# Start-up rework: early PE warm-up, reordered initial loads and angle reduction, moved modulation steps, and new stage order in the sliding-window attention pipeline

A Trainium2 kernel in raw Bass, reviewed for correctness before it was run.

## The reference

~~~python
import jax, jax.numpy as jnp
from jax import lax
import numpy as np
D_MODEL = 1024
BATCH = 1
SEQ = 512
DEPTH = 2
HEAD_DIM = 64
N_Q_A = 16
N_KV_A = 2
GROUP_A = N_Q_A // N_KV_A
WINDOW = 128
BLOCK = 128
N_H_B = 16
ROT_DIM = HEAD_DIM // 4
ROPE_THETA = 500000.0
D_FF = -(-8 * D_MODEL // (3 * 256)) * 256
N_MIXERS = 2
N_A = (DEPTH + 1) // 2
N_B = DEPTH // 2
QKV_A = (N_Q_A + 2 * N_KV_A) * HEAD_DIM
QKV_B = 3 * N_H_B * HEAD_DIM
EPS = 1e-6
def rmsnorm(x, gain):
    xf = x.astype(jnp.float32)
    y = xf * lax.rsqrt(jnp.mean(xf * xf, axis=-1, keepdims=True) + EPS)
    return (y * gain.astype(jnp.float32)).astype(x.dtype)
def partial_rope(x, positions):
    half = ROT_DIM // 2
    inv_freq = jnp.power(jnp.float32(ROPE_THETA), -jnp.arange(half, dtype=jnp.float32) * 2.0 / ROT_DIM)
    ang = positions.astype(jnp.float32)[:, :, None, None] * inv_freq
    cos, sin = jnp.cos(ang), jnp.sin(ang)
    xr = x[..., :ROT_DIM].astype(jnp.float32)
    x1, x2 = xr[..., :half], xr[..., half:]
    rot = jnp.concatenate([x1 * cos - x2 * sin, x2 * cos + x1 * sin], axis=-1).astype(x.dtype)
    return jnp.concatenate([rot, x[..., ROT_DIM:]], axis=-1)
def sliding_window_sink_attention(h, positions, w_qkv, q_gain, k_gain, sinks, w_o):
    B, S, _ = h.shape
    qkv = h @ w_qkv
    q, k, v = jnp.split(qkv, [N_Q_A * HEAD_DIM, (N_Q_A + N_KV_A) * HEAD_DIM], axis=-1)
    q = q.reshape(B, S, N_Q_A, HEAD_DIM)
    k = k.reshape(B, S, N_KV_A, HEAD_DIM)
    v = v.reshape(B, S, N_KV_A, HEAD_DIM)
    q = partial_rope(rmsnorm(q, q_gain), positions)
    k = partial_rope(rmsnorm(k, k_gain), positions)
    q = q.reshape(B, S, N_KV_A, GROUP_A, HEAD_DIM)
    pad = jnp.zeros((B, BLOCK, N_KV_A, HEAD_DIM), k.dtype)
    kp = jnp.concatenate([pad, k], axis=1)
    vp = jnp.concatenate([pad, v], axis=1)
    scale = HEAD_DIM ** -0.5
    q_idx = jnp.arange(BLOCK)[:, None] + BLOCK
    k_idx = jnp.arange(2 * BLOCK)[None, :]
    rel = q_idx - k_idx
    band = (rel >= 0) & (rel < WINDOW)
    sink_logit = sinks.astype(jnp.float32).reshape(1, N_KV_A, GROUP_A, 1, 1)
    def block_fn(i):
        start = i * BLOCK
        qb = lax.dynamic_slice_in_dim(q, start, BLOCK, axis=1)
        kb = lax.dynamic_slice_in_dim(kp, start, 2 * BLOCK, axis=1)
        vb = lax.dynamic_slice_in_dim(vp, start, 2 * BLOCK, axis=1)
        s = jnp.einsum('bqkgd,bskd->bkgqs', qb, kb).astype(jnp.float32) * scale
        valid = band & (start - BLOCK + k_idx >= 0)
        s = jnp.where(valid, s, -jnp.inf)
        sink_col = jnp.broadcast_to(sink_logit, s.shape[:-1] + (1,))
        p = jax.nn.softmax(jnp.concatenate([s, sink_col], axis=-1), axis=-1)[..., :-1]
        o = jnp.einsum('bkgqs,bskd->bqkgd', p.astype(vb.dtype), vb)
        return o.reshape(B, BLOCK, N_Q_A * HEAD_DIM)
    out = lax.map(block_fn, jnp.arange(S // BLOCK))
    out = jnp.moveaxis(out, 0, 1).reshape(B, S, N_Q_A * HEAD_DIM)
    return out @ w_o
def stick_breaking_attention(h, w_qkv, w_o):
    B, S, _ = h.shape
    qkv = h @ w_qkv
    q, k, v = jnp.split(qkv, 3, axis=-1)
    q = q.reshape(B, S, N_H_B, HEAD_DIM)
    k = k.reshape(B, S, N_H_B, HEAD_DIM)
    v = v.reshape(B, S, N_H_B, HEAD_DIM)
    scale = HEAD_DIM ** -0.5
    k_idx = jnp.arange(S)[None, :]
    def block_fn(i):
        start = i * BLOCK
        qb = lax.dynamic_slice_in_dim(q, start, BLOCK, axis=1)
        z = jnp.einsum('bqhd,bshd->bhqs', qb, k).astype(jnp.float32) * scale
        t_idx = start + jnp.arange(BLOCK)[:, None]
        strict = k_idx < t_idx
        log_beta = jax.nn.log_sigmoid(z)
        log_one_minus = jnp.where(strict, jax.nn.log_sigmoid(-z), 0.0)
        rc = lax.cumsum(log_one_minus, axis=3, reverse=True)
        after = jnp.pad(rc[..., 1:], ((0, 0), (0, 0), (0, 0), (0, 1)))
        a = jnp.where(strict, jnp.exp(log_beta + after), 0.0)
        o = jnp.einsum('bhqs,bshd->bqhd', a.astype(v.dtype), v)
        return o.reshape(B, BLOCK, N_H_B * HEAD_DIM)
    out = lax.map(block_fn, jnp.arange(S // BLOCK))
    out = jnp.moveaxis(out, 0, 1).reshape(B, S, N_H_B * HEAD_DIM)
    return out @ w_o
def swiglu(h, w_gate, w_up, w_down):
    return (jax.nn.silu(h @ w_gate) * (h @ w_up)) @ w_down
def first_inputs(seed: int = 0) -> dict:
    key = jax.random.key(seed)
    ks = jax.random.split(key, 20)
    f32 = jnp.float32
    nrm = lambda k, shape, s: jax.random.normal(k, shape, f32) * s
    x = jax.random.normal(ks[0], (BATCH, SEQ, D_MODEL), f32)
    c = jax.random.normal(ks[1], (BATCH, D_MODEL), f32)
    offset = jax.random.randint(ks[2], (BATCH, 1), 0, 4096, dtype=jnp.int32)
    positions = offset + jnp.arange(SEQ, dtype=jnp.int32)[None, :]
    return {
        'x': x,
        'c': c,
        'positions': positions,
        'ada_w': nrm(ks[3], (DEPTH, D_MODEL, 6 * D_MODEL), 0.5 * D_MODEL ** -0.5),
        'ada_b': nrm(ks[4], (DEPTH, 6 * D_MODEL), 0.01),
        'norm1_g': 1.0 + nrm(ks[5], (DEPTH, D_MODEL), 0.05),
        'norm2_g': 1.0 + nrm(ks[6], (DEPTH, D_MODEL), 0.05),
        'wqkv_a': nrm(ks[7], (N_A, D_MODEL, QKV_A), D_MODEL ** -0.5),
        'q_norm_a': 1.0 + nrm(ks[8], (N_A, HEAD_DIM), 0.05),
        'k_norm_a': 1.0 + nrm(ks[9], (N_A, HEAD_DIM), 0.05),
        'sinks_a': nrm(ks[10], (N_A, N_Q_A), 1.0),
        'wo_a': nrm(ks[11], (N_A, N_Q_A * HEAD_DIM, D_MODEL), (N_Q_A * HEAD_DIM) ** -0.5),
        'wqkv_b': nrm(ks[12], (N_B, D_MODEL, QKV_B), D_MODEL ** -0.5),
        'wo_b': nrm(ks[13], (N_B, N_H_B * HEAD_DIM, D_MODEL), (N_H_B * HEAD_DIM) ** -0.5),
        'w_gate': nrm(ks[14], (DEPTH, D_MODEL, D_FF), D_MODEL ** -0.5),
        'w_up': nrm(ks[15], (DEPTH, D_MODEL, D_FF), D_MODEL ** -0.5),
        'w_down': nrm(ks[16], (DEPTH, D_FF, D_MODEL), D_FF ** -0.5),
    }
def first_block(x, c, positions, ada_w, ada_b, norm1_g, norm2_g, wqkv_a, q_norm_a, k_norm_a,
              sinks_a, wo_a, wqkv_b, wo_b, w_gate, w_up, w_down):
    cond = jax.nn.silu(c)
    for i in range(DEPTH):
        mod = (cond @ ada_w[i] + ada_b[i])[:, None, :]
        sh1, sc1, g1, sh2, sc2, g2 = jnp.split(mod, 6, axis=-1)
        h = rmsnorm(x, norm1_g[i]) * (1.0 + sc1) + sh1
        j = i // N_MIXERS
        if i % N_MIXERS == 0:
            y = sliding_window_sink_attention(h, positions, wqkv_a[j], q_norm_a[j], k_norm_a[j],
                                              sinks_a[j], wo_a[j])
        else:
            y = stick_breaking_attention(h, wqkv_b[j], wo_b[j])
        x = x + g1 * y
        h = rmsnorm(x, norm2_g[i]) * (1.0 + sc2) + sh2
        x = x + g2 * swiglu(h, w_gate[i], w_up[i], w_down[i])
    return x
DEPTH_2 = 1
D_CONV = D_MODEL
CONV_A_WIDTH = 3
EXPAND = 2
D_INNER = EXPAND * D_MODEL
N_HEADS = D_INNER // HEAD_DIM
N_GROUPS = 4
D_STATE = 128
SSD_CONV_WIDTH = 4
CHUNK = 128
D_XBC = D_INNER + 2 * N_GROUPS * D_STATE
D_FF_2 = 2816
FFN_CONV_WIDTH = 3
N_IN = 2 * D_MODEL + 3 * D_CONV + D_INNER + D_XBC + N_HEADS
EPS_2 = 1e-5
DT_MIN = 1e-3
DT_MAX = 1e-1
def rmsnorm_2(x, w):
    xf = x.astype(jnp.float32)
    y = xf * lax.rsqrt(jnp.mean(xf * xf, axis=-1, keepdims=True) + EPS_2)
    return (y * w.astype(jnp.float32)).astype(x.dtype)
def causal_dwconv(x, w):
    k, c = w.shape
    return lax.conv_general_dilated(
        x, w[:, None, :].astype(x.dtype), window_strides=(1,), padding=[(k - 1, 0)],
        dimension_numbers=("NWC", "WIO", "NWC"), feature_group_count=c)
def ssd_chunked_scan(xh, dt, a, bmat, cmat):
    b, s, h, p = xh.shape
    g, n = bmat.shape[-2:]
    j = h // g
    c = s // CHUNK
    x_ = (xh.astype(jnp.float32) * dt[..., None]).reshape(b, c, CHUNK, g, j, p)
    log_a = jnp.moveaxis((dt * a).reshape(b, c, CHUNK, g, j), 2, -1)
    bc = bmat.astype(jnp.float32).reshape(b, c, CHUNK, g, n)
    cc = cmat.astype(jnp.float32).reshape(b, c, CHUNK, g, n)
    a_cum = jnp.cumsum(log_a, axis=-1)
    causal = jnp.tril(jnp.ones((CHUNK, CHUNK), dtype=bool))
    seg = a_cum[..., :, None] - a_cum[..., None, :]
    decay_in = jnp.exp(jnp.where(causal, seg, -jnp.inf))
    cb = jnp.einsum("bclgn,bcsgn->bcgls", cc, bc)
    y_diag = jnp.einsum("bcgjls,bcsgjp->bclgjp", cb[:, :, :, None] * decay_in, x_)
    decay_to_end = jnp.exp(a_cum[..., -1:] - a_cum)
    states = jnp.einsum("bclgn,bcgjl,bclgjp->bcgjpn", bc, decay_to_end, x_)
    chunk_decay = jnp.exp(a_cum[..., -1])
    def step(carry, inp):
        st, dec = inp
        return carry * dec[..., None, None] + st, carry
    init = jnp.zeros((b, g, j, p, n), jnp.float32)
    _, prev = lax.scan(step, init, (jnp.moveaxis(states, 1, 0), jnp.moveaxis(chunk_decay, 1, 0)))
    prev = jnp.moveaxis(prev, 0, 1)
    y_off = jnp.einsum("bclgn,bcgjpn,bcgjl->bclgjp", cc, prev, jnp.exp(a_cum))
    return (y_diag + y_off).reshape(b, s, h, p)
def gated_group_rmsnorm(y, z, w):
    bsz, s, d = y.shape
    yf = (y.astype(jnp.float32) * jax.nn.silu(z.astype(jnp.float32))).reshape(bsz, s, N_GROUPS, d // N_GROUPS)
    yf = yf * lax.rsqrt(jnp.mean(yf * yf, axis=-1, keepdims=True) + EPS_2)
    return (yf.reshape(bsz, s, d) * w.astype(jnp.float32)).astype(y.dtype)
def hybrid_mixer(u, w_in, conv_a_w, w_a_out, ssd_conv_w, ssd_conv_b, dt_bias, a_log,
                 d_skip, ssd_norm_w, w_s_out, w_o):
    bsz, s, _ = u.shape
    proj = u @ w_in
    sizes = [D_MODEL, D_MODEL, D_CONV, D_CONV, D_CONV, D_INNER, D_XBC, N_HEADS]
    offsets = np.cumsum(sizes)[:-1].tolist()
    gate_a, gate_s, b_a, c_a, v_a, z, xbc, dt_raw = jnp.split(proj, offsets, axis=-1)
    y_a = (b_a * causal_dwconv(c_a * v_a, conv_a_w)) @ w_a_out
    xbc = jax.nn.silu(causal_dwconv(xbc, ssd_conv_w) + ssd_conv_b)
    xs, bs, cs = jnp.split(xbc, [D_INNER, D_INNER + N_GROUPS * D_STATE], axis=-1)
    xh = xs.reshape(bsz, s, N_HEADS, HEAD_DIM)
    dt = jax.nn.softplus(dt_raw.astype(jnp.float32) + dt_bias.astype(jnp.float32))
    a = -jnp.exp(a_log.astype(jnp.float32))
    y = ssd_chunked_scan(xh, dt, a,
                         bs.reshape(bsz, s, N_GROUPS, D_STATE),
                         cs.reshape(bsz, s, N_GROUPS, D_STATE))
    y = y + d_skip.astype(jnp.float32)[:, None] * xh.astype(jnp.float32)
    y = y.reshape(bsz, s, D_INNER).astype(u.dtype)
    y_s = gated_group_rmsnorm(y, z, ssd_norm_w) @ w_s_out
    merged = jax.nn.sigmoid(gate_a) * y_a + jax.nn.sigmoid(gate_s) * y_s
    return merged @ w_o
def conv_gated_mlp(v, w_up, ffn_conv_w, ffn_conv_b, w_down):
    hv = v @ w_up
    h1, h3 = jnp.split(hv, 2, axis=-1)
    h1 = causal_dwconv(h1, ffn_conv_w) + ffn_conv_b
    return (jax.nn.silu(h1) * h3) @ w_down
def second_inputs(seed: int = 0) -> dict:
    key = jax.random.key(seed)
    ks = jax.random.split(key, 24)
    f32 = jnp.float32
    def nrm(k, shape, scale):
        return jax.random.normal(k, shape, f32) * scale
    dt0 = jnp.exp(jax.random.uniform(ks[9], (DEPTH_2, N_HEADS), f32)
                  * (np.log(DT_MAX) - np.log(DT_MIN)) + np.log(DT_MIN))
    dt_bias = dt0 + jnp.log(-jnp.expm1(-dt0))
    return {
        "x": nrm(ks[0], (BATCH, SEQ, D_MODEL), 1.0),
        "norm_mix_w": 1.0 + nrm(ks[1], (DEPTH_2, D_MODEL), 0.02),
        "w_in": nrm(ks[2], (DEPTH_2, D_MODEL, N_IN), D_MODEL ** -0.5),
        "conv_a_w": nrm(ks[3], (DEPTH_2, CONV_A_WIDTH, D_CONV), CONV_A_WIDTH ** -0.5),
        "w_a_out": nrm(ks[4], (DEPTH_2, D_CONV, D_MODEL), D_CONV ** -0.5),
        "ssd_conv_w": nrm(ks[5], (DEPTH_2, SSD_CONV_WIDTH, D_XBC), SSD_CONV_WIDTH ** -0.5),
        "ssd_conv_b": nrm(ks[6], (DEPTH_2, D_XBC), 0.02),
        "dt_bias": dt_bias,
        "a_log": jnp.log(jax.random.uniform(ks[7], (DEPTH_2, N_HEADS), f32, 1.0, 16.0)),
        "d_skip": 1.0 + nrm(ks[8], (DEPTH_2, N_HEADS), 0.02),
        "ssd_norm_w": 1.0 + nrm(ks[10], (DEPTH_2, D_INNER), 0.02),
        "w_s_out": nrm(ks[11], (DEPTH_2, D_INNER, D_MODEL), D_INNER ** -0.5),
        "w_o": nrm(ks[12], (DEPTH_2, D_MODEL, D_MODEL), D_MODEL ** -0.5),
        "norm_ffn_w": 1.0 + nrm(ks[13], (DEPTH_2, D_MODEL), 0.02),
        "w_up": nrm(ks[14], (DEPTH_2, D_MODEL, 2 * D_FF_2), D_MODEL ** -0.5),
        "ffn_conv_w": nrm(ks[15], (DEPTH_2, FFN_CONV_WIDTH, D_FF_2), FFN_CONV_WIDTH ** -0.5),
        "ffn_conv_b": nrm(ks[16], (DEPTH_2, D_FF_2), 0.02),
        "w_down": nrm(ks[17], (DEPTH_2, D_FF_2, D_MODEL), D_FF_2 ** -0.5),
        "final_norm_w": 1.0 + nrm(ks[18], (D_MODEL,), 0.02),
    }
def second_block(x, norm_mix_w, w_in, conv_a_w, w_a_out, ssd_conv_w, ssd_conv_b, dt_bias,
              a_log, d_skip, ssd_norm_w, w_s_out, w_o, norm_ffn_w, w_up, ffn_conv_w,
              ffn_conv_b, w_down, final_norm_w):
    h = x
    for l in range(DEPTH_2):
        u = rmsnorm_2(h, norm_mix_w[l])
        h = h + hybrid_mixer(u, w_in[l], conv_a_w[l], w_a_out[l], ssd_conv_w[l], ssd_conv_b[l],
                             dt_bias[l], a_log[l], d_skip[l], ssd_norm_w[l], w_s_out[l], w_o[l])
        v = rmsnorm_2(h, norm_ffn_w[l])
        h = h + conv_gated_mlp(v, w_up[l], ffn_conv_w[l], ffn_conv_b[l], w_down[l])
    return rmsnorm_2(h, final_norm_w)
def setup_inputs(seed=0):
    out = dict(first_inputs(seed))
    for name, value in second_inputs(seed + 1).items():
        if name != "x":
            out[name + "_2"] = value
    return out
def reference(
    x, c, positions, ada_w, ada_b, norm1_g, norm2_g, wqkv_a, q_norm_a, k_norm_a, sinks_a, wo_a,
    wqkv_b, wo_b, w_gate, w_up, w_down, norm_mix_w_2, w_in_2, conv_a_w_2, w_a_out_2,
    ssd_conv_w_2, ssd_conv_b_2, dt_bias_2, a_log_2, d_skip_2, ssd_norm_w_2, w_s_out_2, w_o_2,
    norm_ffn_w_2, w_up_2, ffn_conv_w_2, ffn_conv_b_2, w_down_2, final_norm_w_2,
):
    x = first_block(
        x, c, positions, ada_w, ada_b, norm1_g, norm2_g, wqkv_a, q_norm_a, k_norm_a, sinks_a,
        wo_a, wqkv_b, wo_b, w_gate, w_up, w_down,
    )
    return second_block(
        x, norm_mix_w_2, w_in_2, conv_a_w_2, w_a_out_2, ssd_conv_w_2, ssd_conv_b_2, dt_bias_2,
        a_log_2, d_skip_2, ssd_norm_w_2, w_s_out_2, w_o_2, norm_ffn_w_2, w_up_2, ffn_conv_w_2,
        ffn_conv_b_2, w_down_2, final_norm_w_2,
    )
_drawn_inputs = setup_inputs
def setup_inputs(seed=0):
    import zlib
    import numpy as np
    out = dict(_drawn_inputs(seed))
    spreads = {}
    factors = {'ada_b': 2.677,
     'norm1_g': 3.039,
     'q_norm_a': 8.0,
     'k_norm_a': 8.0,
     'sinks_a': 6.577,
     'norm_mix_w_2': 2.67,
     'ssd_conv_b_2': 16.14,
     'd_skip_2': 200.0,
     'ssd_norm_w_2': 115.284,
     'norm_ffn_w_2': 19.622,
     'ffn_conv_b_2': 27.287,
     'final_norm_w_2': 21.705}
    for name, (base, spread) in spreads.items():
        noise = np.random.default_rng([zlib.crc32(name.encode()), seed]).standard_normal(out[name].shape)
        drawn = base * np.exp(spread * noise) if base else spread * noise
        out[name] = __import__('jax').numpy.asarray(drawn.astype(out[name].dtype))
    for name, factor in factors.items():
        out[name] = (out[name] * factor).astype(out[name].dtype)
    return out
~~~

## The kernel before

This version passed the check below.

Parts that the change does not touch are left out, as marked.

~~~python
from collections import deque
from contextlib import ExitStack
from typing import NamedTuple
import numpy as np
import concourse.bass as bass
from concourse import mybir
F = mybir.dt.float32
R = mybir.dt.float32r
I32 = mybir.dt.int32
ACT = mybir.ActivationFunctionType
ALU = mybir.AluOpType
P = 128
S = 512
D = 1024
KD = D // P
DFF = 2816
KF = DFF // P
HALF = 12
UNITS = 360
NRAW = 3
NW = 3
NSLOT = 39
NADA = 6
NCOL = 760
LOWER = 3
PAIR = 3.6
SSD_EVERY = 2.5
SSD_LEAD = 4
UNNORMED = (4, 5)
NEG = -1.0e30
EPS1 = 1e-6
EPS2 = 1e-5
MODS = [(0, 1), (0, 0), (0, 2), (0, 3), (0, 4), (0, 5)] + [(1, j) for j in range(6)]
# ... lines 34 to 39 left out
CONST, NCONST = spans([
# ... lines 41 to 43 left out
VEC, NVEC = spans([
# ... lines 45 to 48 left out
def constants():
# ... lines 50 to 72 left out
    put("invf", np.tile(inv, 4)[None, :])
# ... lines 74 to 85 left out
class Score:
# ... lines 87 to 116 left out
    def gemm(self, src, K, outs, order="k", rows=P, evac=None, then=None, hold=False, frees=False):
        M = range(len(outs))
# ... lines 119 to 133 left out
    def rows(self, src, half):
        for k in range(KD):
            u, b = [self.block("qkv_b", k, 2 * D + S * half + P * j) for j in range(4)][0]
            for t in range(4):
# ... lines 138 to 143 left out
                yield 1
def run(gen):
    for _ in gen:
        pass
def woven(main, side, every, lead=0, rest=True):
    n, left = -lead, True
    for _ in main:
# ... lines 151 to 156 left out
    if rest:
        run(side)
def some(gen, n):
    for _ in range(n):
        if next(gen, None) is None:
            return
        yield 1
def score():
# ... lines 165 to 171 left out
    def mods():
        for j in range(2, 12):
            for k in range(KD):
                if k == 3 and j in (3, 6):
                    column_sums(j - 1)
                tick("fma", 8 * j + k)
                yield 1
            if j == 7:
                column_sums(6, 7)
                yield 1
    def stats(sid, d, last):
        tick("sq", sid, d, last)
    def rstd(sid):
        tick("total", sid)
        tick("scaled", sid)
        tick("pow", sid)
    def norm(n, sums=()):
        first, second = sums or (None, None)
        tick("modsum", first) if sums else tick("warm", 1)
        rstd(n)
        if sums:
            tick("modrows", first)
            tick("modsum", second)
            tick("modrows", second)
        else:
            tick("warm", 1)
        tick("spread", n)
        if sums:
            tick("modturn", first)
            tick("modturn", second)
        else:
            tick("warm", 1)
        for k in range(KD):
            tick("norm", n, k)
            if k == 2 and s.kept:
                s.cut(s.kept.pop())
        for js in sums:
            tick("modadd", js)
    def h(n):
        return lambda k: ("h", n, k)
    def squares_of(n):
        def then(tile):
# ... lines 214 to 218 left out
    def unnormed_first(n, outs):
        m = len(outs)
        tiles = []
        k = 0
        for i, _ in enumerate(gemm(lambda k: ("r", n, k), KD, outs, evac=tiles.append, frees=True)):
            if i == 8:
                rstd(n)
            if i == 14:
                tick("spread", n)
                tick("factor", n)
            if i >= 15 and i >= m * (k + 1) + 1:
                tick("norm", n, k)
                k += 1
        for k in range(k, KD):
            tick("norm", n, k)
        for i, tile in enumerate(tiles):
            s.soon(1 + 4 * i, "rescale", n, tile)
            s.soon(2 + 4 * i, "evac", tile)
    mod = mods()
    def some_mods(n):
        yield from some(mod, n)
    def quarter_rows(q, ks=range(KD)):
        for k in ks:
            tick("pre", q, k)
        if 7 in ks:
            tick("rows", q)
    def quarter_norm(q):
        tick("premod", q)
        for k in (2 * q, 2 * q + 1):
            tick("norm", 0, k)
    for d in range(KD):
        stats(0, d, d == KD - 1)
    tick("angles")
    rstd(0)
    s.cut(0, 0)
    quarter_rows(0, range(6))
    tick("spread", 0)
    quarter_rows(0, range(6, 8))
    quarter_norm(0)
    s.cut(1, 0)
    s.cut(2, 0)
    tick("sines")
    done = set()
    def queries():
        flying = []
        def advance():
            for stage in (1, 2, 0, 3):
                for it in flying:
                    if it[0] == stage:
                        tick(("scores", "exps", "turned", "values")[stage], *it[1])
                        done.add((stage, *it[1]))
            yield 1
            for it in flying[:]:
                it[0] += 1
                if it[0] == 4:
                    flying.remove(it)
        for t in range(8):
            for pair in range(2):
                flying.append([0, (t, pair)])
                yield from advance()
                next(mod)
                if pair == 0 and t < 7:
                    assert t + 1 in evacuated
                    tick("query", t + 1)
        while flying:
            yield from advance()
    evacuated = set()
    def qkv_done(tile):
        tick("evac", tile)
        evacuated.add(tile[1])
    def group(order, *ts):
        return gemm(h(0), KD, [("qkv_a", P * t, ("qkv", t)) for t in ts], order, evac=qkv_done)
    first = group([(k, m) for k in range(4) for m in range(6)] + [(k, m) for k in range(4, KD) for m in range(3)] +
                  [(k, m) for m in range(3, 6) for k in range(4, KD)], 8, 9, 0, 1, 2, 3)
    for q, n in ((1, 6), (2, 7), (3, 1)):
        run(some(first, n))
        quarter_rows(q)
        run(some(first, 1))
        quarter_norm(q)
        if q == 2:
            run(woven(some(first, 6), some_mods(3), 2))
    run(some(first, 2))
    tick("tables")
    run(woven(some(first, 11), some_mods(3), 3))
    tick("kstat")
    tick("krope")
    tick("query", 0)
    run(some(first, 3))
    tick("kspread")
    tick("vturn")
    run(some(first, 3))
    def rest():
        yield from first
        yield from group("m", 4, 5, 6, 7)
    side = queries()
    run(woven(rest(), side, PAIR, 1 - PAIR, rest=False))
    def project(src, K, mat, rp, n, beside=None):
        def outs(d):
            return [(mat, P * i, ("res", rp, i)) for i in range(d, d + 4)]
        first = gemm(src, K, outs(0), then=squares_of(n))
        if beside is not None:
            run(woven(some(first, 4 * (K - 1)), *beside))
        run(first)
        run(gemm(src, K, outs(4), "m", then=squares_of(n), hold=n not in UNNORMED))
    def project_first(ahead):
        def squares(tile):
            stats(1, tile[2], tile[2] == KD - 1)
        K = KD - 1
        order = [(k, m) for k in range(K) for m in range(4)] + [(k, 4) for k in range(K)] + [(K, m) for m in range(5)]
        order += [(k, m) for m in range(5, 8) for k in range(KD)]
        steps = gemm(lambda k: ("oa", k), KD, [("wo_a", P * i, ("res", 0, i)) for i in range(8)], order, then=squares, hold=True)
        def as_ready():
            for k in range(K):
                while (3, k, 1) not in done:
                    next(ahead, None)
                yield from some(steps, 4)
            yield from some(steps, K)
        run(woven(as_ready(), ahead, PAIR))
        run(woven(some(steps, 8), some_mods(2), 3))
        column_sums(3, 4)
        run(steps)
    def ffn(l, n):
        mats = (f"gate{l}", f"up{l}", 0) if l < 2 else ("up", "up", DFF)
        for part, (f0, f1) in enumerate(((0, HALF), (HALF, KF))):
            def grow():
                for f in range(f0, f1, 2):
# ... lines 345 to 349 left out
                    else:
                        yield from gemm(h(n), KD, outs)
            run(woven(grow(), some_mods(200 if part else 30), 6) if l == 0 else grow())
            rp = (1, 4, 7)[l] + part
            def squares(tile):
                if part:
                    squares_of(n + 1)(tile)
            def fall():
                for d0, order in ((0, "k"), (4, "m" if part else "k")):
                    yield from gemm(lambda k: ("f", l, f0 + k), f1 - f0,
                                    [(f"down{l}{part}", P * d, ("res", rp, d)) for d in range(d0, d0 + 4)], order, then=squares,
                                    hold=part and d0 == 4 and n + 1 not in UNNORMED)
            run(woven(fall(), some_mods(200 if part else 16), 6) if l == 0 else fall())
    project_first(side)
    norm(1)
    ffn(0, 1)
    assert next(mod, None) is None
    norm(2, ((8, 9), (10, 11)))
    def qk(t):
        return gemm(h(2), KD, [("qkv_b", P * t, ("q", t)), ("qkv_b", D + P * t, ("k", t))])
    fly = []
    def sticks(t, last=False):
# ... lines 372 to 384 left out
        while last and fly:
            advance()
            yield 2
    run(s.rows(h(2), 0))
    run(qk(0))
    for t in range(1, 8):
# ... lines 391 to 535 left out
def program(nc, ctx, io, ticks):
    def signal(name, by=1):
        return Signal(ctx.enter_context(nc.semaphore(name)), by)
# ... lines 539 to 554 left out
    sums_dram = nc.dram_tensor("sums", (32, S), F, kind="Internal").ap()
    ya_dram = nc.dram_tensor("ya", (KD, P, S), F, kind="Internal").ap()
# ... lines 557 to 563 left out
    X = alloc("X", [P, KD, S])
# ... lines 565 to 585 left out
    psum = [ctx.enter_context(nc.psum_tensor(f"pb{i}", [P, S], F))[:, :] for i in range(8)]
# ... lines 587 to 617 left out
    SQ = [slot(i) for i in (1, 2, 3)]
    TN = [slot(i) for i in (4, 5, 6)]
# ... lines 620 to 627 left out
    QSQ = [slot(i) for i in (0, 1, 2, 3, 39)]
    QG = [slot(i) for i in (13, 14, 15, 17, 40)]
    QR = [slot(i) for i in (18, 19, 20)]
    qt = slot(21)
    SM = [slot(i) for i in (4, 5, 6, 10, 41, 42)]
    PT = [slot(i) for i in (16, 22, 8, 45)]
    OT = [slot(i) for i in (43, 44)]
    SG = [slot(i) for i in (7, 8, 9, 10, 11, 12)]
    U3 = [slot(i) for i in (13, 14, 15)]
    KQ = [slot(i) for i in (12, 13, 14, 15, 16, 17)]
    VALS = [slot(i) for i in (18, 19, 20, 21, 22, 23, 24, 25)]
    RS = [slot(i) for i in (26, 27, 28, 29)]
    AB = [slot(i) for i in (7, 8, 9, 10, 11, 30)]
    PS = [slot(i) for i in (31, 32)]
    AT = [slot(i) for i in (33, 34, 35, 36)]
    CC = [slot(i) for i in (9, 10)]
    CT = [slot(i) for i in (11, 12)]
    SPILL = [slot(i) for i in (17, 18, 19, 20)]
# ... lines 646 to 648 left out
    ROW = [slot(i) for i in (7, 8)]
    XS = [[slot(9 + 4 * s + j) for j in range(4)] for s in range(3)]
    Bt = slot(21)
    Ct = [slot(22), slot(23)]
    XD = [slot(i) for i in (24, 25, 26, 27)]
    CB, Bn = slot(28), slot(39)
    old = CONST["perm"][0]
    STMP = [slot(40), stmp1[:, :], cst[:, old:old + S]]
    ST = [slot(i) for i in (30, 31, 32)]
    SGM = [slot(i) for i in (33, 34, 35, 41, 42, 43)]
    EX = [slot(i) for i in (36, 37, 38, 44, 45, 46)]
    U2 = [slot(i) for i in (29, 6)]
    ZT = [slot(3), C("late")]
    FACTOR = slot(30)
    YA = [slot(i) for i in (13, 14, 15, 16, 24, 25, 26, 27)]
    SIG = [slot(i) for i in (28, 30, 31, 32, 21, 22, 23, 33)]
# ... lines 665 to 684 left out
    LASTX = {0: None}
# ... lines 686 to 699 left out
    def tensor(e):
# ... lines 701 to 710 left out
        EV_ACT = {"qkv", "gate", "vr", "q", "k", "c", "spill", "ga", "gs", "z", "x"}
# ... lines 712 to 751 left out
        def modsum(js):
            b = take(("mod", js))
            for n, j in enumerate(js):
                w.wait_ge(v_mod, ("fma", 8 * j + 7))
                for half in range(2):
                    g = 64 * n + 32 * half
                    i = e.matmul(b[g:g + 32, :], C("one").to_broadcast([P, 32]), modacc[j][:, S * half:S * half + S], start=True, stop=True,
                                 skip_group_check=True)
            i.then_inc(*t_mod.up(*js))
            give(("mod", js), a_att, ("modrows", js))
        def modturn(js):
# ... lines 763 to 765 left out
            for d in range(4):
                i = e.transpose(b[:, P * d:P * d + 64 * len(js)], sums_at(js)[n, quarter(d)], ident[n, n])
            i.then_inc(*t_mod.up(("columns", js)))
            give(("columns", js), v_mod, ("add", js[-1]))
        def pre(q, k):
# ... lines 771 to 773 left out
            g = slice(32 * (k % 4), 32 * (k % 4) + 32)
            i = e.matmul(b[g, :], condp[:, 32 * k:32 * k + 32], early_part(q, k), start=k < 4, stop=k >= 4, skip_group_check=True)
            if k == 7:
                i.then_inc(*t_mod.up(("pre", q)))
        def premod(q):
            b = bank(("pre", q))
            w.wait_ge(d_in, "vec")
            w.wait_ge(a_att, ("rows", q))
            for d in (2, 3, 0, 1):
                i = e.matmul(b[:, d:d + 1], modrow[q % 2][:, quarter(d)], C("one"), start=True, stop=True, skip_group_check=True)
            i.then_inc(*t_mod.up(("premod", q)))
            give(("pre", q), v_mod, ("quarter", q))
        def total(sid):
            b = take(("stat", sid))
            w.wait_ge(d_in, "vec")
            n = nstat(sid)
            w.wait_ge(v_norm if sid == 0 else p_sum, (sid, n - 1))
            for c in range(4):
                i = e.matmul(b[:, c:c + 1], acc[:, quarter(c)], C("one"), start=c == 0, stop=sid in UNNORMED, skip_group_check=True)
            if sid in UNNORMED:
                i.then_inc(*t_norm.up(("total", sid)))
                give(("stat", sid), v_norm, ("scaled", sid))
                return
            w.wait_ge(a_sq, (sid, n))
            for c in range(4):
                i = e.matmul(b[:, c:c + 1], sq_of(sid, n)[:, quarter(c)], C("one"), start=False, stop=True, skip_group_check=True)
            i.then_inc(*t_norm.up(("total", sid)))
            give(("stat", sid), v_norm, ("scaled", sid))
        def warm(n):
            b = take("warm")
            for _ in range(n):
                e.matmul(b, ident, cst[:, 0:S], start=True, stop=True)
            give("warm", None, None)
        def spread(sid):
            r = stat[sid][1]
            b = take(("rstd", sid))
            w.wait_ge(p_pow, sid)
            for c in range(4):
                i = e.matmul(b[:, quarter(c)], r[:, c:c + 1].to_broadcast([P, P]), ident, start=True, stop=True)
            i.then_inc(*t_norm.up(("spread", sid)))
            if sid in UNNORMED:
                give(("rstd", sid), a_sq, ("factor", sid))
            elif not isinstance(sid, int):
                give(("rstd", sid), v_norm, ("gnorm", sid[1], 3))
        def norm(n, k):
            if k == 7 and n not in UNNORMED:
                give(("rstd", n), v_norm, ("norm", n, 7))
        def head_stats(t):
            b = take(("qstat", t))
            w.wait_ge(a_att, ("sq", t))
            for c in range(4):
                i = e.matmul(b[:, 2 * c:2 * c + 2], QSQ[qn(t) % 5][:, quarter(c)], C("heads"), start=c == 0, stop=True, skip_group_check=True)
            i.then_inc(*t_att.up(("qstat", t)))
            give(("qstat", t), v_att, ("qstat", t))
        def turn_halves(t):
            b = take(("rope", t))
            w.wait_ge(d_late, "in")
            w.wait_ge(a_ev, ("qkv", qn(t) + 7 if t == "k" else t) if t != "k" else ("qkv", 8))
            e.matmul(b, C("perm"), QG[qn(t) % 5], start=True, stop=True).then_inc(*t_att.up(("rope", t)))
            give(("rope", t), v_att, ("rope2", t))
        def tables():
            w.wait_ge(a_att, "sin")
            for name, src in (("cos", cosN), ("sin", sinN)):
                b = take((name, "table"))
                for c in range(4):
                    i = e.transpose(b[:, quarter(c)], src[:, quarter(c)], ident)
                i.then_inc(*t_att.up(name))
                give((name, "table"), a_att, name + "T")
        def kspread():
# ... lines 843 to 845 left out
            for i in range(8):
                c, g = divmod(i, 2)
                m = e.matmul(b[halfp(g), quarter(c)], r[:, i:i + 1].to_broadcast([P, 64]), ident, start=True, stop=True)
            m.then_inc(*t_att.up("kspread"))
            give("kspread", v_att, "kr")
        def vturn():
            b = take("vturn")
            w.wait_ge(a_ev, ("qkv", 9))
            for c in range(4):
                i = e.transpose(b[:, quarter(c)], vraw[:, quarter(c)], ident)
            i.then_inc(*t_att.up("vturn"))
            give("vturn", a_att, "vn")
        def query(t):
            head_stats(t)
            turn_halves(t)
        def scores(t, pair):
# ... lines 862 to 865 left out
            for i in (2 * pair, 2 * pair + 1):
                lo = first_key(i)
                for h in range(2):
                    p = halfp(h)
                    m = e.matmul(b[h][:, 256 * (i % 2) + lo:256 * (i % 2) + 256], q[p, quarter(i)], kr[p, i * P - P + lo:(i + 1) * P],
                                 start=True, stop=True)
            m.then_inc(*t_att.up(("s", t, pair)))
            for h in range(2):
                give(("s", t, pair, h), v_att, ("max", t, 2 * pair + 1, h))
        def turned(t, pair):
            for i in (2 * pair, 2 * pair + 1):
# ... lines 877 to 879 left out
                for h in range(2):
                    for c in range(first_key(i) // P, 2):
                        sl = slice(256 * h + P * c, 256 * h + P * c + P)
                        m = e.transpose(b[:, sl], sm[:, sl], ident)
                m.then_inc(*t_att.up(("p", t, i)))
                give(("p", t, i), a_att, ("p", t, i))
        def values(t, pair):
            for i in (2 * pair, 2 * pair + 1):
                first = first_key(i) // P
                pT = PT[(4 * t + i) % 4]
                o = take(("o", t)) if i == 0 else bank(("o", t))
# ... lines 891 to 908 left out
        def start(t, i):
# ... lines 910 to 914 left out
            for h in range(2):
                p = halfp(h)
                e.matmul(b[h][:, 0:wd], q[p, quarter(i)], k[p, 0:wd], start=True, stop=True).then_inc(*t_stick.up(("z", t, i, h)))
            for h in range(2):
                give(("z", t, i, h), a_stick, ("b", t, i, h))
# ... lines 920 to 966 left out
        def dtsum():
            b = take(("dt",))
            w.wait_ge(v_ssd, "dtp")
            e.matmul(b[0:32, :], C("fold"), dtp, start=True, stop=True).then_inc(*t_mm.up(("tile", ("dt",))))
        def xrow(g, c):
            b = take(("xrow", g, c))
# ... lines 973 to 991 left out
        def state(g, c):
            b = take(("state", g, c))
            w.wait_ge(a_ssd, ("bn", g))
            w.wait_ge(p_ssd, ("st", g, c))
            e.matmul(b, Bn[:, quarter(c)], STMP[c], start=True, stop=True).then_inc(*t_ssd.up(("state", g, c)))
            give(("state", g, c), v_ssd, ("state", g, c))
        def output(g, j):
# ... lines 999 to 1043 left out
    def scalar(e):
        w = Waits(e)
        def cut(u):
# ... lines 1047 to 1049 left out
            e.activation(whi[:, u % NW, :], raw[:, u % NRAW, :], ACT.Copy).then_inc(*a_cut.up(u))
        def sq(sid, d, last):
            if sid == 0:
                w.wait_ge(d_x[d], "in")
# ... lines 1054 to 1068 left out
        def factor(n):
            w.wait_ge(t_norm, ("spread", n))
            e.activation(FACTOR, bank(("rstd", n)), ACT.Copy).then_inc(*a_sq.up(("factor", n)))
        def norm(n, k):
            _, shift, _, _ = norm_gain(n, k)
            hi, _ = h_out[k]
# ... lines 1075 to 1093 left out
        def rows(q):
            w.wait_ge(t_mod, ("pre", q))
            if q >= 2:
                w.wait_ge(t_mod, ("premod", q - 2))
            e.activation(modrow[q % 2], bank(("pre", q)), ACT.Copy).then_inc(*a_att.up(("rows", q)))
        def modrows(js):
# ... lines 1100 to 1117 left out
        def evac(tile):
# ... lines 1119 to 1123 left out
            if kind == "qkv":
# ... lines 1125 to 1132 left out
                if n >= 5:
                    w.wait_ge(t_att, ("qstat", n - 6 if n > 5 else "k"))
                    w.wait_ge(v_att, ("rope", n - 6 if n > 5 else "k"))
                e.activation(QSQ[n % 5], b, ACT.Square).then_inc(*a_att.up(("sq", t)))
                e.activation(QG[n % 5], b, ACT.Copy, scale=W("kg" if c == 8 else "qg")).then_inc(*a_ev.up(tile))
            elif kind == "gate":
# ... lines 1139 to 1286 left out
        def decay(g, h):
# ... lines 1288 to 1298 left out
            e.activation(sg, sg, ACT.Exp, scale=-1.0).then_inc(*a_ssd.up(("sg", g, h)))
        w.wait_ge(d_in, "vec")
        e.activation(cond, W("c", 0, 8), ACT.Silu)
        w.wait_ge(v_att, "zeros")
# ... lines 1303 to 1316 left out
    def vector(e):
# ... lines 1318 to 1321 left out
        def lower_weights(u):
            w.wait_ge(a_cut, u)
            e.tensor_tensor(wlo[:, u % NW, :], raw[:, u % NRAW, :], whi[:, u % NW, :].bitcast(F), ALU.subtract).then_inc(*v_cut.up(u))
        def sq(sid, d, last):
            if sid == 0 and 0 < d < 7:
                w.wait_ge(a_sq, (0, d))
                if d > 1:
                    w.wait_ge(v_norm, (0, d - 1))
                e.tensor_tensor(acc, acc, sq_of(0, d), ALU.add).then_inc(*v_norm.up((0, d)))
        def fma(n):
            j, k = divmod(n, KD)
            a, o = ada[(n - 16) % NADA], modacc[j]
            w.wait_ge(d_ada[(n - 16) % NADA], n)
            if k == 0:
                w.wait_ge(*((t_mod, j - 2) if 3 < j < 10 else (a_att, "cond")))
                e.tensor_scalar(o, a, cond[:, 0:1], None, ALU.mult).then_inc(*v_mod.up(("fma", n)))
            else:
                w.wait_ge(v_mod, ("fma", n - 1))
                e.scalar_tensor_tensor(o, a, cond[:, k:k + 1], o, ALU.mult, ALU.add).then_inc(*v_mod.up(("fma", n)))
        def premod(q):
            n, b = slice(2 * q, 2 * q + 2), bank(("pre", q))
            w.wait_ge(t_mod, ("premod", q))
            e.tensor_tensor(mod[0, 1][:, n], b[:, 2:4], W("ada_b", 8 + 2 * q, 2), ALU.add).then_inc(*v_mod.up(("scale", q)))
            e.tensor_tensor(mod[0, 0][:, n], b[:, 0:2], W("ada_b", 2 * q, 2), ALU.add).then_inc(*v_mod.up(("quarter", q)))
# ... lines 1346 to 1351 left out
        def add_bias(js, n, j):
            l, jj = MODS[j]
            w.wait_ge(t_mod, ("columns", js))
            w.wait_ge(d_in, "vec")
            plain = jj not in (1, 4)
            halves = lambda ap: ap.rearrange("p (h d) -> p h d", h=2)
# ... lines 1358 to 1364 left out
        def scaled(sid):
            scale, eps = stat_eps(sid)
            w.wait_ge(t_norm, ("total", sid))
            e.tensor_scalar(stat[sid][0], bank(("stat", sid))[:, 0:4], scale, eps, ALU.mult, ALU.add).then_inc(*v_norm.up(("scaled", sid)))
        def norm(n, k):
            gain, shift, mg, ms = norm_gain(n, k)
            if n in UNNORMED:
# ... lines 1372 to 1418 left out
        def final(k):
            w.wait_ge(t_norm, ("spread", 6))
            w.wait_ge(v_res, xkey(8, k))
            e.scalar_tensor_tensor(X[:, k, :], X[:, k, :], W("fin", k), bank(("rstd", 6)), ALU.mult, ALU.mult).then_inc(
                *v_norm.up(("final", k), ("norm", 6, k)))
        def conv(u, t, name, tiles, width, i, key):
            e.tensor_scalar(t, u, W(name, (width - 1) * tiles + i), None, ALU.mult).then_inc(*v_conv.up((key, "tap", 0)))
            for d in range(1, width):
                w.wait_ge(v_conv, (key, "tap", d - 1))
                last = [key] if d == width - 1 else []
                e.scalar_tensor_tensor(t[:, d:], u[:, :S - d], W(name, (width - 1 - d) * tiles + i), t[:, d:], ALU.mult, ALU.add).then_inc(
                    *v_conv.up((key, "tap", d), *last))
        def residual(tile):
# ... lines 1432 to 1535 left out
        def kspread():
            w.wait_ge(t_att, "kspread")
            w.wait_ge(v_att, ("rope", "k"))
            e.tensor_tensor(kr, kr, bank("kspread"), ALU.mult).then_inc(*v_att.up("kr"))
        def query(t):
            head_stats(t)
            rope(t)
# ... lines 1543 to 1647 left out
        def cb(g):
            c4 = lambda ap: ap.rearrange("p (c l) -> p c l", c=4)
            w.wait_ge(t_ssd, ("cb", g))
            if g:
# ... lines 1652 to 1676 left out
        e.memset(sinN, 0.0).then_inc(*v_att.up("blank"))
        w.wait_ge(d_in, "vec")
        do = {"unnormed": unnormed, "rescale": rescale, "lower": lower_weights, "sq": sq, "fma": fma, "modadd": modadd, "premod": premod, "scaled": scaled, "norm": norm, "gnorm": gnorm, "final": final,
              "evac": evac, "kstat": lambda: head_stats("k"), "krope": lambda: rope("k"), "kspread": kspread, "query": query, "scores": scores,
              "exps": exps, "turned": turned, "values": values, "parts": parts, "turn": turn, "gather": gather, "dtgain": dtgain, "dtfold": dtfold, "dtturn": dtturn,
              "xrow": xrow, "cb": cb, "state": state, "masked": masked, "output": output, "conv": conv_x, "gated": gated,
              "tables": lambda: e.tensor_scalar(nsinks, W("sinks", 0, 16), -1.0, None, ALU.mult).then_inc(*v_att.up("nsinks"))}
        for name, *a in ticks:
            if name in do:
                do[name](*a)
    def gpsimd(e):
        w = Waits(e)
        TWO_PI = 2.0 * np.pi
        C1 = 6.28125
        C2 = float(np.float32(round((TWO_PI - C1) * 2 ** 19) / 2 ** 19))
        C3 = float(TWO_PI - C1 - C2)
        MAGIC = 12582912.0
        LIM = 3.1415925
        steps = [0]
        def next_step(op):
            op.then_inc(*p_rope.up(steps[0]))
            w.wait_ge(p_rope, steps[0])
            steps[0] += 1
        def reduce_angle(x, k, scale, shift):
            next_step(e.tensor_scalar(k, x, scale / TWO_PI, shift, ALU.mult, ALU.add))
            next_step(e.tensor_scalar(k, k, MAGIC, None, ALU.add))
            next_step(e.tensor_scalar(k, k, -MAGIC, None, ALU.add))
            for c in (C1, C2, C3):
                next_step(e.tensor_scalar(part, k, -c / scale, None, ALU.mult))
                next_step(e.tensor_tensor(x, x, part, ALU.add))
        def angles():
            blocks = lambda ap: ap.rearrange("p (c r) -> p c r", c=4)
            w.wait_ge(d_in, "vec")
            w.wait_ge(d_pos, "pos")
            next_step(e.tensor_copy(part[:, 0:4], pos[:, :]))
            next_step(e.tensor_tensor(blocks(ang), blocks(C("invf")), part[:, 0:4].unsqueeze(2).to_broadcast([P, 4, 8]), ALU.mult))
            reduce_angle(ang, turn, 1.0 / 4096, 0.0)
            next_step(e.tensor_copy(ang2, ang))
            reduce_angle(ang2, turn, 1.0, 0.25)
            next_step(e.tensor_scalar(ang2, ang2, float(np.pi / 2), None, ALU.add))
            reduce_angle(ang, turn, 1.0, 0.0)
            e.tensor_scalar(ang2, ang2, LIM, -LIM, ALU.min, ALU.max).then_inc(*p_rope.up("cos"))
            e.tensor_scalar(ang, ang, LIM, -LIM, ALU.min, ALU.max).then_inc(*p_rope.up("sin"))
        def pow_(sid):
            v, r = stat[sid]
            w.wait_ge(v_norm, ("scaled", sid))
            e.tensor_tensor(r, v, C("half", 0, 4), ALU.pow).then_inc(*p_pow.up(sid))
        def head_pow(t):
            v, r = qstat[t]
            w.wait_ge(v_att, ("qstat", t))
            e.tensor_tensor(r, v, C("half", 0, 8), ALU.pow).then_inc(*p_pow.up(("q", t)))
        def add(sid, d):
            if 0 < d < nstat(sid):
                if d == 1:
                    w.wait_ge(a_sq, (sid, 0))
                else:
                    w.wait_ge(p_sum, (sid, d - 1))
                w.wait_ge(a_sq, (sid, d))
                e.tensor_tensor(acc, acc, sq_of(sid, d), ALU.add).then_inc(*p_sum.up((sid, d)))
        def sq(sid, d, last):
            if sid:
                add(sid, d)
        def per_head(ap, c, g):
            o = 32 * c + 8 * g
            return ap[:, o:o + 8].unsqueeze(2).to_broadcast([P, 8, 64])
        def h8(ap):
            return ap.rearrange("p (h r) -> p h r", h=8)
        def xrow(g, c):
            if c < 3:
                w.wait_ge(v_ssd, ("xd", g, c))
                w.wait_ge(a_ssd, "dec")
                if g:
                    w.wait_ge(t_ssd, ("state", g - 1, c))
                e.tensor_tensor(h8(STMP[c]), h8(XD[c]), per_head(dec, c, g), ALU.mult).then_inc(*p_ssd.up(("st", g, c)))
        def masked(g, h):
            ex = EX[(8 * g + h) % 6]
            w.wait_ge(a_ssd, ("ex", g, h))
            w.wait_ge(a_ssd, ("x", 20 + g))
            e.tensor_tensor(ex[:, P:], ex[:, P:], Ct[g % 2][:, P:], ALU.mult).then_inc(*p_ssd.up(("ex", g, h)))
        do = {"angles": angles, "pow": pow_, "kstat": lambda: head_pow("k"), "query": head_pow, "sq": sq,
              "gadd": lambda i: add(("g", i // 4), i % 4), "xrow": xrow, "masked": masked}
        for name, *a in ticks:
            if name in do:
                do[name](*a)
    def sync(e):
        w = Waits(e)
        loaded = [0, 16]
        def load():
            u = loaded[0]
            if u < UNITS:
                loaded[0] += 1
                if u >= NRAW:
                    w.wait_ge(v_cut, u - NRAW)
                e.dma_start(raw[:, u % NRAW, :], io["stream"][u]).then_inc(*d_raw[u % NRAW].up(u))
        def ada_in(n):
            j, k = divmod(n, KD)
            l, jj = MODS[j]
            return io["ada_w"][l, k * P:(k + 1) * P, jj * D:(jj + 1) * D]
        def fma(n):
            while loaded[1] < min(96, n + NADA):
                q = loaded[1]
                loaded[1] += 1
                if q >= 16 + NADA:
                    w.wait_ge(v_mod, ("fma", q - NADA))
                e.dma_start(ada[(q - 16) % NADA], ada_in(q)).then_inc(*d_ada[(q - 16) % NADA].up(q))
        def evac(tile):
            if tile[0] == "spill":
# ... lines 1784 to 1787 left out
            w.wait_ge(v_ssd, ("scan", 3))
            e.dma_start(sums_dram, dtac[0:32, :]).then_inc(*d_sums.up("out"))
            w.wait_ge(d_sums, "out")
            row(0)
        def row(n):
            if n < 32:
                if n >= 2:
                    w.wait_ge(a_ssd, ("ex", *divmod(n - 2, 8)))
                e.dma_start(ROW[n % 2], sums_dram[n:n + 1, :].to_broadcast([P, S])).then_inc(*d_row[n % 2].up(n))
        def fetch(i):
            w.wait_ge(d_ya[i], "out")
            if i < 4:
                w.wait_ge(v_half, ("gy", 4 + i))
            else:
                w.wait_ge(t_ssd, ("y", 3, 7))
            e.dma_start(YA[i], ya_dram[i]).then_inc(*d_ya[i].up("in"))
        def final(k):
            w.wait_ge(v_norm, ("final", k))
            e.dma_start(io["outT"][k * P:(k + 1) * P, :], X[:, k, :]).then_inc(*d_out.up(k))
        soon = CONST["perm"][0]
        e.dma_start(cst[:, 0:soon], io["consts"][:, 0:soon]).then_inc(*d_in.up("cst"))
        e.dma_start(vec[:, :], io["vecs"]).then_inc(*d_in.up("vec"))
        e.dma_start(pos[:, :], io["positions"]).then_inc(*d_pos.up("pos"))
        for d in range(KD):
            e.dma_start(X[:, d, :], io["xT"][d * P:(d + 1) * P, :]).then_inc(*d_x[d].up("in"))
        for q in range(4):
            for k in range(KD):
                if (q, k) in ((0, 4), (1, 0), (1, 2), (2, 0), (3, 0), (3, 4)):
                    load()
                if (q, k) == (3, 0):
                    fma(13)
                parts = io["ada_w"][0, k * P:(k + 1) * P, 0:2 * D].rearrange("p (j c) -> p j c", j=2)
                e.dma_start(early_part(q, k).rearrange("p (j c) -> p j c", j=2), parts[:, :, 256 * q:256 * q + 256]).then_inc(
                    *d_early[q, k].up("in"))
        e.dma_start(cst[:, soon:], io["consts"][:, soon:]).then_inc(*d_late.up("in"))
        fma(16)
        def dtgain():
            w.wait_ge(v_mod, ("fma", 93))
            e.dma_start(wdt, io["wdt"]).then_inc(*d_wdt.up("in"))
        do = {"dtgain": dtgain, "lower": lambda u: load() if u > 2 else None, "fma": fma, "evac": evac, "dtturn": dtturn, "decay": lambda g, h: row(8 * g + h + 1), "fetch": fetch, "final": final}
        for name, *a in ticks:
            if name in do:
                do[name](*a)
        w.wait_ge(d_out, KD - 1)
    engines = tensor, scalar, vector, gpsimd, sync
    signals = [d_in, d_pos, d_out, *d_x, *d_raw, *d_ada, *d_early.values(), d_late, *d_ya, *d_row, d_sums, d_wdt, t_mm, t_mod, t_norm, t_att, t_stick, t_ssd, a_cut, a_half,
               a_ev, a_sq, a_att, a_stick, a_ssd, v_cut, v_half, v_ev, v_mod, v_norm, v_res, v_att, v_stick, v_ssd, v_conv, p_sum,
               p_pow, p_rope, p_ssd]
    for engine in engines:
        engine(Dry())
    for s in signals:
        s.n = 0
    return engines
def kernel_body(nc, io, blocks):
    with ExitStack() as ctx:
        s = score()
        blocks += s.blocks
        tensor, scalar, vector, gpsimd, sync = program(nc, ctx, io, s.ticks)
        block = ctx.enter_context(nc.Block())
        block.tensor(tensor)
        block.scalar(scalar)
        block.vector(vector)
        block.gpsimd(gpsimd)
# ... lines 1851 to 1900 left out
SHAPES = {
# ... lines 1902 to 1904 left out
def kernel(**inputs):
# ... lines 1906 to 1908 left out
    io = {n: nc.dram_tensor(n, shape, dt, kind="ExternalInput").ap() for n, (shape, dt) in SHAPES.items()}
    io["outT"] = nc.dram_tensor("outT", (D, S), F, kind="ExternalOutput").ap()
# ... lines 1911 to 1915 left out
~~~

## The change

The change shortens the start of the kernel. The PE runs dummy matmuls on the first constants while the inputs arrive, and more of them before the first normalised tiles are ready, so that its clock is already up when real work begins. The angle reduction on GpSimd is split so that the first norm's `pow` is not stuck behind it, and the early modulation loads get the DMA queue ahead of later weight and `ada` loads. In the attention pipeline the next pair's scores are issued before the previous pair's transposes, so that the softmax engines get work sooner.

~~~diff
--- before.py
+++ after.py
@@ -245,25 +245,29 @@
     def quarter_norm(q):
         tick("premod", q)
         for k in (2 * q, 2 * q + 1):
             tick("norm", 0, k)
+    tick("warm", 18, 172)
     for d in range(KD):
         stats(0, d, d == KD - 1)
     tick("angles")
     rstd(0)
+    tick("sine")
     s.cut(0, 0)
-    quarter_rows(0, range(6))
+    quarter_rows(0)
     tick("spread", 0)
-    quarter_rows(0, range(6, 8))
-    quarter_norm(0)
+    tick("premod", 0)
+    tick("warm", 6, 172)
+    for k in range(2):
+        tick("norm", 0, k)
     s.cut(1, 0)
     s.cut(2, 0)
     tick("sines")
     done = set()
     def queries():
         flying = []
         def advance():
-            for stage in (1, 2, 0, 3):
+            for stage in (1, 0, 2, 3):
                 for it in flying:
                     if it[0] == stage:
                         tick(("scores", "exps", "turned", "values")[stage], *it[1])
                         done.add((stage, *it[1]))
@@ -295,12 +299,12 @@
         quarter_rows(q)
         run(some(first, 1))
         quarter_norm(q)
         if q == 2:
-            run(woven(some(first, 6), some_mods(3), 2))
+            run(some(first, 6))
     run(some(first, 2))
     tick("tables")
-    run(woven(some(first, 11), some_mods(3), 3))
+    run(woven(some(first, 11), some_mods(6), 2))
     tick("kstat")
     tick("krope")
     tick("query", 0)
     run(some(first, 3))
@@ -798,12 +802,13 @@
             for c in range(4):
                 i = e.matmul(b[:, c:c + 1], sq_of(sid, n)[:, quarter(c)], C("one"), start=False, stop=True, skip_group_check=True)
             i.then_inc(*t_norm.up(("total", sid)))
             give(("stat", sid), v_norm, ("scaled", sid))
-        def warm(n):
+        def warm(n, width=S):
             b = take("warm")
+            w.wait_ge(d_in, "cst")
             for _ in range(n):
-                e.matmul(b, ident, cst[:, 0:S], start=True, stop=True)
+                e.matmul(b[:, 0:width], ident, cst[:, 0:width], start=True, stop=True)
             give("warm", None, None)
         def spread(sid):
             r = stat[sid][1]
             b = take(("rstd", sid))
@@ -1713,8 +1718,9 @@
             reduce_angle(ang, turn, 1.0 / 4096, 0.0)
             next_step(e.tensor_copy(ang2, ang))
             reduce_angle(ang2, turn, 1.0, 0.25)
             next_step(e.tensor_scalar(ang2, ang2, float(np.pi / 2), None, ALU.add))
+        def sine():
             reduce_angle(ang, turn, 1.0, 0.0)
             e.tensor_scalar(ang2, ang2, LIM, -LIM, ALU.min, ALU.max).then_inc(*p_rope.up("cos"))
             e.tensor_scalar(ang, ang, LIM, -LIM, ALU.min, ALU.max).then_inc(*p_rope.up("sin"))
         def pow_(sid):
@@ -1752,9 +1758,9 @@
             ex = EX[(8 * g + h) % 6]
             w.wait_ge(a_ssd, ("ex", g, h))
             w.wait_ge(a_ssd, ("x", 20 + g))
             e.tensor_tensor(ex[:, P:], ex[:, P:], Ct[g % 2][:, P:], ALU.mult).then_inc(*p_ssd.up(("ex", g, h)))
-        do = {"angles": angles, "pow": pow_, "kstat": lambda: head_pow("k"), "query": head_pow, "sq": sq,
+        do = {"angles": angles, "sine": sine, "pow": pow_, "kstat": lambda: head_pow("k"), "query": head_pow, "sq": sq,
               "gadd": lambda i: add(("g", i // 4), i % 4), "xrow": xrow, "masked": masked}
         for name, *a in ticks:
             if name in do:
                 do[name](*a)
@@ -1811,16 +1817,17 @@
         for d in range(KD):
             e.dma_start(X[:, d, :], io["xT"][d * P:(d + 1) * P, :]).then_inc(*d_x[d].up("in"))
         for q in range(4):
             for k in range(KD):
-                if (q, k) in ((0, 4), (1, 0), (1, 2), (2, 0), (3, 0), (3, 4)):
+                if (q, k) in ((0, 4), (1, 0), (1, 2), (3, 0)):
                     load()
-                if (q, k) == (3, 0):
-                    fma(13)
                 parts = io["ada_w"][0, k * P:(k + 1) * P, 0:2 * D].rearrange("p (j c) -> p j c", j=2)
                 e.dma_start(early_part(q, k).rearrange("p (j c) -> p j c", j=2), parts[:, :, 256 * q:256 * q + 256]).then_inc(
                     *d_early[q, k].up("in"))
         e.dma_start(cst[:, soon:], io["consts"][:, soon:]).then_inc(*d_late.up("in"))
+        fma(13)
+        load()
+        load()
         fma(16)
         def dtgain():
             w.wait_ge(v_mod, ("fma", 93))
             e.dma_start(wdt, io["wdt"]).then_inc(*d_wdt.up("in"))
~~~

## The check

The check is the build for the chip, then a run in the instruction-level simulator with its race detector on. The run must end, and the outputs must be finite and agree with the reference within bounds. The ways it can end:

A. it passes
B. a data race: two accesses to the same memory (SBUF, PSUM or DRAM) that nothing orders, a PSUM bank conflict among them
C. a semaphore race: a wait that different increments can meet, or an increment or clear that is not ordered with a wait and can change what the wait sees
D. deadlock or hang: instructions wait on each other for ever, whether the build finds the cycle, the simulator stops, or the run times out
E. NaN or inf turns up in an output or on the way
F. wrong values: finite, but they differ from the reference by more than the check allows
G. a read of memory that was never written or still holds another tile's data, or an access out of bounds
H. the build refuses the kernel: no space, an operand or instruction that the hardware rules do not allow, or a check of the builder such as low-precision accumulation
I. the chip stops the program with an error

## The review, before the run

**Warm-up bank.** `warm` does `take("warm")`, writes `b[:, 0:width]` and then `give("warm", None, None)`. Only the PE touches that bank before its next owner, so program order is enough. Counting from eight free banks: warm takes 0, stat 1, pre 2, rstd 3, and the second warm 4. The six-tile gemm then takes 5, 6, 7, 0, 1, 2 and `pre(1)` takes 4. That is eight in all, the same shape as before with banks renamed. The gemm's waits on banks 1 and 2 are for `("scaled", 0)` and `("quarter", 0)`, both from earlier ticks.

**Warm-up operands.** `ident` and `cst[:, 0:172]` must lie inside the first DMA, `cst[:, 0:soon]`. The visible early constants are ident 128, one 1, heads 2, half 8 and invf 32, which is 171, so a `soon` of 172 is plausible. The `spans` list is not shown, so a small risk remains.

**Warm-up wait, the least trusted place.** The new line is `w.wait_ge(d_in, "cst")`. `d_in` is one semaphore for two DMAs that sync issues back to back with nothing between them: `cst[:, 0:soon]` with `d_in.up("cst")`, then `vec` with `d_in.up("vec")`. At 16 per DMA, "cst" means 16 and "vec" means 32.

- Every other wait on `d_in` in the visible code asks for "vec". At 32 both DMAs must have finished, whatever their order. `total` asks for "vec" even though its matmul uses only `C("one")`.
- The new wait asks for 16 while both DMAs are in flight. The Trainium skill, "DMA: Bandwidth & Descriptors", says DMAs from one issuer do not complete in FIFO order. It also says a partial count can be filled by a later DMA's engine increments.
- So `vec` completing first, or a mix such as 10 + 6, meets 16 while `cst` is still being written. The first warm tick is the PE's first work, so no earlier wait covers it.
- Other signals keep the discipline. `d_x[d]` and `d_early[q, k]` have one DMA each. `d_raw` and `d_ada` are per slot, and a slot's next DMA is issued only after a wait on its consumer. `d_out` is waited on only at its total. The new wait breaks that rule. The detector should report a wait that different increments can meet; the data race on `cst` is the same fault seen from the memory side.

**Sync loads.** There are still six loads before the tick loop. u=3 waits for `v_cut` 0 at (3,0); u=4 and u=5 wait for 1 and 2 after the early parts. Cuts 0 to 2 need only quarter 0's data, so there is no cycle. `fma(13)` fetches 16–18 and `fma(16)` fetches 19–21, with no wait below 22.

**Modulation steps.** 3 + 3 became 6, all before `kstat`. They are n = 16..21, all prefetched, and no `column_sums` falls inside them.

**GpSimd split.** `pow(0)` shares no buffers with `angles` or `sine`. `next_step` drains before `pow`, `steps` keeps counting, and "cos" and "sin" are still signalled once. `pow(0)` needs only the vector's `scaled`, so there is no cycle.

**Quarter 0 order.** `pre` 6–7 and `rows` now precede `spread`. They need only `d_early[0, k]` and `cond`, so this is safe.

**Stage order (1, 0, 2, 3).** Scores of item C now precede the transposes of C−2. Two `SM` slots per item and six slots hold exactly C, C−1 and C−2, so the reuse is against C−3, turned in the previous advance. The four `PT` slots hold C−2 and C−3 as before. Score banks are released on the vector's `max`, which most likely belongs to the scores tick. Small statistics buffers are out of view, which leaves a little risk of deadlock.

**Numerics.** The warm-up results are never read and the arithmetic is otherwise unchanged.

Chances: A 22%, B 7%, C 62%, D 5%, E 0.5%, F 1%, G 1.5%, H 1%, I 0%.

Forecast: C

## The result

The version failed with a semaphore race.

~~~text
SemaphoreRace: PE (I-80) waits for semaphore $100 d_in >= 16, which can be met by SP (I-18751) (incremented it to 16) and also by SP (I-18752) (incremented it to 32): on hardware the wait may pass after either.
~~~

## The repair

A later version passed the same check. Against the failing version:

~~~diff
--- before.py
+++ after.py
@@ -799,19 +799,19 @@
                 give(("stat", sid), v_norm, ("scaled", sid))
                 return
             w.wait_ge(a_sq, (sid, n))
             for c in range(4):
                 i = e.matmul(b[:, c:c + 1], sq_of(sid, n)[:, quarter(c)], C("one"), start=False, stop=True, skip_group_check=True)
             i.then_inc(*t_norm.up(("total", sid)))
             give(("stat", sid), v_norm, ("scaled", sid))
         def warm(n, width=S):
             b = take("warm")
-            w.wait_ge(d_in, "cst")
+            w.wait_ge(d_in, "vec")
             for _ in range(n):
                 e.matmul(b[:, 0:width], ident, cst[:, 0:width], start=True, stop=True)
             give("warm", None, None)
         def spread(sid):
             r = stat[sid][1]
             b = take(("rstd", sid))
             w.wait_ge(p_pow, sid)
             for c in range(4):
                 i = e.matmul(b[:, quarter(c)], r[:, c:c + 1].to_broadcast([P, P]), ident, start=True, stop=True)
~~~

## Why

**The fault.** One new line in `warm` causes the failure: `w.wait_ge(d_in, "cst")`. The semaphore `d_in` counts two DMAs, which `sync` issues back to back:

- `e.dma_start(cst[:, 0:soon], io["consts"][:, 0:soon]).then_inc(*d_in.up("cst"))`
- `e.dma_start(vec[:, :], io["vecs"]).then_inc(*d_in.up("vec"))`

No wait stands between them, so both can be in flight together. The tool's numbers are 16 after the first and 32 after the second. "cst" therefore stands for 16 and "vec" for 32.

A count of 16 says that sixteen increments have arrived, but not from which transfer. "DMA: Bandwidth & Descriptors" of the Trainium skill states that a DMA's engines finish independently and each adds its own part. It also states that DMAs from one issuer need not complete in issue order. The count can reach 16 through `cst` alone, through `vec` alone, or through a mixture. That is the message: the wait for `d_in >= 16` "can be met by SP (I-18751) (incremented it to 16) and also by SP (I-18752) (incremented it to 32)". The two increments are the two DMAs above, and the waiter on PE is the wait in `warm`.

**Why it appears with this change.** In the version before, `warm` had no wait, and its visible calls are all in `norm(n)`. By then the PE had already passed `w.wait_ge(d_in, "vec")` in `total`, through the first `rstd(0)`. The change puts `tick("warm", 18, 172)` ahead of everything else, so it becomes the first work in the tick list and needs a wait of its own. The target chosen was the partial count. The other visible waits on `d_in` (in `total`, `premod`, `add_bias`, `angles` and the preambles of `scalar` and `vector`) ask for "vec".

**The repair.** It is one line: `w.wait_ge(d_in, "vec")`. At 32 both transfers must have delivered all their increments, in whatever order they finish, so the first constants are in SBUF when the matmul reads `ident` and `cst[:, 0:width]`. This cures the fault and does not merely hide it, because the wait now holds in every completion order. Its price is that the first warm-up matmuls also wait for `vec`; how much time that costs is not shown.

Giving the `cst` transfer a semaphore of its own would also make its full count unambiguous and would let the warm-up start before `vec` lands (not run). The waits for "vec" that now also cover `cst`, such as the one in `angles` before it reads `C("invf")`, would then no longer count its increments, so those readers would need to be checked too. Dropping the wait would leave nothing in the printed code to order the first warm-up's reads of `cst` after the load (not run).

**What has nothing to do with it.** The repair leaves the rest of the change as it was, and the result passed. So the moved `load()` and `fma(13)` calls, the split of `angles` and `sine`, the order of `premod`, the stage order `(1, 0, 2, 3)`, the moved modulation steps and the width 172 are not causes of a failure in this check.

**Not settled.** The run does not show whether a warm-up matmul ever read unwritten or half-written constants. The tool objected to the ambiguous wait, not to a value.

## On a chip

The early release could happen on a chip: "DMA: Bandwidth & Descriptors" reports stale partitions on trn2 when two DMAs in flight shared one semaphore. Here the harm to results is probably nil, because `give("warm", None, None)` names no reader and the PE's `total` waits for "vec" before its own matmuls; this rests on the code and was not run.

## The review in hindsight

The review named the right line, the right mechanism and the right letter. The step that decided it was to set the target of the new wait against every increment of that semaphore: "At 16 per DMA, "cst" means 16 and "vec" means 32", with both DMAs issued "with nothing between them". It then checked whether an earlier wait on the same engine could cover the gap, and found that "The first warm tick is the PE's first work, so no earlier wait covers it." The comparison with `total`, which asks for "vec" although the only constant its matmuls read is `C("one")`, points straight at the line that was later put in.

The remaining doubts, namely whether 172 columns fall within the first load and whether the new stage order can deadlock, rested partly on lines that are left out. The passing repair, which keeps both, closes them for this check.

## What to carry to other kernels

When a change adds a wait on a semaphore that several DMAs increment, list the increments that can be in flight together. When they can be in flight together, a partial count such as 16 of 32 does not name the transfer that made it; wait for the full total or give the transfer its own semaphore, and in the second case check that every reader of its data is still ordered after it. When work is moved to the front of an engine's stream, look for the earlier waits it used to rely on, since it now has to bring its own.
